# A change to a kernel

A Trainium2 kernel in raw Bass. Each change is traced through the code before it is run; then its result is given, and at the end why.

## The inputs

From the reference program:

~~~python
D_MODEL = 1024
BATCH = 1
SEQ = 512
DEPTH = 2
EPS = 1e-6
A_WIDTH = 256
A_GROUPS = 4
A_GROUP_DIM = A_WIDTH // A_GROUPS
A_CHUNK = 128
MLA_HEADS = 8
Q_LORA = 384
KV_LORA = 256
QK_NOPE = 64
QK_ROPE = 32
V_DIM = 64
QK_DIM = QK_NOPE + QK_ROPE
ROPE_THETA = 10000.0
Q_BLOCK = 128
POOL_WINDOWS = (2, 4, 8, 16)
C_WIDTH = 256
C_GROUP = C_WIDTH // len(POOL_WINDOWS)
N_BRANCH = 3
SPLITS = (A_WIDTH, 2 * A_WIDTH, 2 * A_WIDTH + Q_LORA, 2 * A_WIDTH + Q_LORA + KV_LORA,
          2 * A_WIDTH + Q_LORA + KV_LORA + QK_ROPE,
          2 * A_WIDTH + Q_LORA + KV_LORA + QK_ROPE + C_WIDTH)
IN_COLS = SPLITS[-1] + N_BRANCH * D_MODEL
PEER_HEADS = 8
N_KEYS = 128
N_EXPERTS = N_KEYS * N_KEYS
PEER_DKEY = 256
PEER_HALF = PEER_DKEY // 2
PEER_TOPK = 16
PEER_BLOCK = 128
kernel_name = "hybrid_gated_mixers_peer_trunk"
_drawn_inputs = setup_inputs
def setup_inputs(seed: int = 0) -> dict:
    key = jax.random.key(seed)
    ks = jax.random.split(key, 24)
    f32 = jnp.float32
    nrm = lambda k, shape, s: jax.random.normal(k, shape, f32) * s
    L, D = DEPTH, D_MODEL
    x = nrm(ks[0], (BATCH, SEQ, D), 1.0)
    c = nrm(ks[1], (BATCH, D), 1.0)
    offs = jax.random.randint(ks[2], (BATCH, 1), 0, 4096, dtype=jnp.int32)
    positions = (offs + jnp.arange(SEQ, dtype=jnp.int32)[None, :]).astype(jnp.int32)
    return {
        "x": x,
        "c": c,
        "positions": positions,
        "w_mod": nrm(ks[3], (L, D, 6 * D), 0.5 * D ** -0.5),
        "b_mod": nrm(ks[4], (L, 6 * D), 0.02),
        "w_in": nrm(ks[5], (L, D, IN_COLS), D ** -0.5),
        "w_s": nrm(ks[6], (L, A_GROUPS, A_CHUNK, A_CHUNK), A_CHUNK ** -0.5),
        "b_s": 1.0 + nrm(ks[7], (L, A_GROUPS, A_CHUNK), 0.02),
        "q_norm": 1.0 + nrm(ks[8], (L, Q_LORA), 0.02),
        "w_uq": nrm(ks[9], (L, Q_LORA, MLA_HEADS * QK_DIM), Q_LORA ** -0.5),
        "kv_norm": 1.0 + nrm(ks[10], (L, KV_LORA), 0.02),
        "w_ukv": nrm(ks[11], (L, KV_LORA, MLA_HEADS * (QK_NOPE + V_DIM)), KV_LORA ** -0.5),
        "w_pool": nrm(ks[12], (L, len(POOL_WINDOWS), C_GROUP, C_GROUP), C_GROUP ** -0.5),
        "pool_scale": 1.0 + nrm(ks[13], (L, C_WIDTH), 0.02),
        "w_a": nrm(ks[14], (L, A_WIDTH, D), A_WIDTH ** -0.5),
        "w_b": nrm(ks[15], (L, MLA_HEADS * V_DIM, D), (MLA_HEADS * V_DIM) ** -0.5),
        "w_c": nrm(ks[16], (L, C_WIDTH, D), C_WIDTH ** -0.5),
        "w_o": nrm(ks[17], (L, D, D), D ** -0.5),
        "w_pq": nrm(ks[18], (L, D, PEER_HEADS * PEER_DKEY), D ** -0.5),
        "sub_keys": nrm(ks[19], (L, PEER_HEADS, 2, N_KEYS, PEER_HALF), PEER_HALF ** -0.5),
        "u_tab": nrm(ks[20], (L, N_EXPERTS, D), D ** -0.5),
        "v_tab": nrm(ks[21], (L, N_EXPERTS, D), 0.5),
        "final_norm": 1.0 + nrm(ks[22], (D,), 0.02),
    }
def setup_inputs(seed=0):
    import zlib
    import numpy as np
    out = dict(_drawn_inputs(seed))
    spreads = {}
    factors = {'b_s': 7.287, 'q_norm': 8.0, 'kv_norm': 8.0, 'pool_scale': 6.129, 'final_norm': 2.831}
    for name, (base, spread) in spreads.items():
        noise = np.random.default_rng([zlib.crc32(name.encode()), seed]).standard_normal(out[name].shape)
        drawn = base * np.exp(spread * noise) if base else spread * noise
        out[name] = __import__('jax').numpy.asarray(drawn.astype(out[name].dtype))
    for name, factor in factors.items():
        out[name] = (out[name] * factor).astype(out[name].dtype)
    return out
~~~

## The kernel

This version passes the check below. Parts that the changes do not touch are left out, as marked.

~~~python
from concourse import bass, mybir
from concourse.alu_op_type import AluOpType as ALU
import numpy as np
ACT = mybir.ActivationFunctionType
AX = mybir.AxisListType.X
F32 = mybir.dt.float32
F32R = mybir.dt.float32r
I32 = mybir.dt.int32
U32 = mybir.dt.uint32
ds = bass.ds
P = 128
DEPTH = 2
D = 1024
KC = D // P
S = 512
TT = S // P
EPS = 1e-6
HEADS, NOPE, ROPE, VD = 8, 64, 32, 64
QK = NOPE + ROPE
HALF = ROPE // 2
Q_LORA, KV_LORA = 384, 256
WINDOWS = (2, 4, 8, 16)
SCALE = 1.0 / float(np.sqrt(QK))
NEG = -3.0e38
PH, TOPK, NKEYS = 8, 16, 128
TB = 32
NTB = S // TB
AG = 4
N_MOD = 6 * KC
MOD_FIRST = 2 * KC
N_IN = 36
P_KR, P_ZV, P_ZU, P_ZP, P_GATE = 5, 6, 8, 10, 12
T_U = 6
N_T = PH * (2 + T_U)
REST = 8
BLK_U = 4
M_ABC = N_IN
M_WO = M_ABC + KC
M_T = M_WO + KC
M_R1 = M_T + N_T
M_G = M_R1 + REST
M_R2 = M_G + NTB * BLK_U
M_V = M_R2 + REST
M_ALL = M_V + P
A_R1 = PH * T_U
A_G = A_R1 + REST
A_R2 = A_G + NTB * BLK_U
N_BANKED = M_V // 2
RAW, RING = 4, 4
LEAD = 2
def order_of_panels():
    order = [("mod", i) for i in range(MOD_FIRST)]
    for p in range(N_IN):
        order.append(("m", p))
        if MOD_FIRST + p < N_MOD:
            order.append(("mod", MOD_FIRST + p))
    order += [("m", m) for m in range(M_ABC, M_T)]
    return order
ORDER = order_of_panels()
N_HEAD = len(ORDER)
RAW_ALL = N_HEAD + M_ALL - M_T
assert RAW_ALL % RAW == 0 and N_HEAD % RAW == 0 and M_T % RING == 0 and M_ALL % RING == 0
RAW_USES = RAW_ALL // RAW
RAW_OF = {what: n for n, what in enumerate(ORDER)}
# ... lines 65 to 101 left out
STEPS = mixer_steps()
class Chain:
    def __init__(self, eng, sem, per_layer):
        self.eng, self.sem, self.per_layer = eng, sem, per_layer
        self.layer, self.base, self.n = 0, 0, 0
    def start(self, layer):
        self.layer, self.base, self.n = layer * self.per_layer, 0, 0
    def mark(self, ins):
        ins.then_inc(self.sem, 1)
        self.n += 1
    def wait(self):
        self.eng.wait_ge(self.sem, self.layer + self.base + self.n)
    def link(self, ins):
        self.mark(ins)
        self.wait()
    def enter(self, i, count):
        self.outer, self.inner, self.count = self.base, self.n, count
        self.base, self.n = i * count + (self.base + self.n), 0
    def leave(self, times):
        assert self.n == self.count, (self.n, self.count)
        self.base, self.n = self.outer, self.inner + times * self.count
DVE_CHAIN = 647
def build_trunk(nc, xT, cT, pos, freq, bands, w_mod, b_mod, w_in, w_sT, b_s, qkv_gain, w_uq, w_ukv,
                w_pool, pool_scale, w_abc, w_o, w_pq, keysT, uT_tab, v_tab, fin_gain, out, dve_chain):
    gate_d = nc.dram_tensor("gate_spill", [3 * KC, P, S], F32, kind="Internal").ap()
    h_d = nc.dram_tensor("expert_spill", [P, P, S], F32, kind="Internal").ap()
    g_d = nc.dram_tensor("weight_spill", [P // AG, P, NTB, AG * TB], F32, kind="Internal").ap()
    top_of = [nc.sbuf_base + -nc.sbuf_base % 32]
    def sb(name, shape, dt=F32, at=None):
        size = 4 * int(np.prod(shape[1:]))
        size += -size % 32
        off = top_of[0] if at is None else at
        if at is None:
            top_of[0] += size
        return nc.alloc_sbuf_tensor_at(name, shape, dt, offset=off)
    x_sb = sb("x_sb", [P, KC, S])
    mov = sb("mov", [P, 2, KC, S], F32R)
    raw = sb("raw", [P, RAW, KC, P])
    whl = sb("whl", [P, RING, 2, KC, P], F32R)
    mod = sb("mod_cols", [P, N_MOD])
    bmod = sb("bmod", [P, N_MOD])
    c_sb = sb("c_sb", [P, KC])
    c_sig = sb("c_sig", [P, KC])
    c_act = sb("c_act", [P, KC])
    fin = sb("fin", [P, KC])
    ident = sb("ident", [P, P])
    ones = sb("ones", [P, P])
    causal = sb("causal", [P, P])
    zeros = sb("zeros", [P, P], F32R)
# ... lines 151 to 156 left out
    bn6 = sb("bn6", [P, TT, 6])
    bn2 = sb("bn2", [P, TT, 2])
    lnr = sb("lnr", [P, TT])
    mx = sb("mx", [P, 2])
    nmx = sb("nmx", [P, 2])
    rsum = sb("rsum", [P, 2])
    rinv = sb("rinv", [P, 2])
    sq = sb("sq", [P, 2, S])
    root = sb("root", [P, S])
    ht = sb("ht", [P, 2, S])
    free = top_of[0]
    qT = sb("qT", [P, HEADS, S])
    kT = sb("kT", [P, HEADS, S])
    mrg = sb("mrg", [P, 2, KC, S], F32R, at=free)
# ... lines 171 to 173 left out
    ukv = sb("ukv", [P, 2, HEADS * (NOPE + VD)], at=y_at)
    tok = sb("tok", [P, 2, HEADS, QK], at=y_at + 8192)
    lat_at = top_of[0]
# ... lines 177 to 189 left out
    pr = sb("pr", [P, 2, S], at=pv_at)
    prT = sb("prT", [P, 2, S], at=pv_at + 4096)
    wpl = sb("wpl", [P, 2, 64])
    ytmp = sb("ytmp", [P, 2, S])
    assert top_of[0] <= nc.sbuf_usable_end, top_of[0]
    top_of[0] = free
    hst = sb("hst", [P, 2, S])
    topv = sb("topv", [P, TT, PH, TOPK])
# ... lines 198 to 220 left out
    top_of[0] = pick_at
# ... lines 222 to 227 left out
    top_of[0] = pick_at + 2 * 4 * NTB * AG * TB
# ... lines 229 to 235 left out
    ang = sb("ang", [P, TT, HALF], at=free + 256)
    turns = sb("turns", [P, TT, HALF], at=free + 512)
    over = sb("over", [P, TT, HALF], at=free + 768)
    ps = nc.alloc_psum_tensor("ps", [P, 8, S], F32)
    sem = nc.alloc_semaphore
    raw_in = [sem(f"raw_in{i}") for i in range(RAW)]
    hi_done, lo_done, gemm_done = sem("hi_done"), sem("lo_done"), sem("gemm_done")
    mod_done = sem("mod_done")
    bank_free = [sem("bank0_free"), sem("bank1_free")]
    start_in, consts_made, rope_made = sem("start_in"), sem("consts_made"), sem("rope_made")
    c_ready = sem("c_ready")
    params_in, mid_in, keys_in = sem("params_in"), sem("mid_in"), sem("keys_in")
    ws_masked = sem("ws_masked")
    sq_ready, sq_used, ssq_done = sem("sq_ready"), sem("sq_used"), sem("ssq_done")
    root_ready, rstd_ready = sem("root_ready"), sem("rstd_ready")
    t_ready, t_hi, mov_ready = sem("t_ready"), sem("t_hi"), sem("mov_ready")
    lat_norm = sem("lat_norm")
    ln_var, ln_root, ln_ready = sem("ln_var"), sem("ln_root"), sem("ln_ready")
    proj_ready, tok_act, tok_dve = sem("proj_ready"), sem("tok_act"), sem("tok_dve")
    turn_ready, turn_act, turn_dve = sem("turn_ready"), sem("turn_act"), sem("turn_dve")
    side_ready, side_out = sem("side_ready"), sem("side_out")
# ... lines 257 to 262 left out
    merged, merged_hi, merged_lo = sem("merged"), sem("merged_hi"), sem("merged_lo")
# ... lines 264 to 272 left out
    v_done, x_added = sem("v_done"), sem("x_added")
    out_ready, out_done = sem("out_ready"), sem("out_done")
    dve_step, setup_step = sem("dve_step"), sem("setup_step")
    def raw_n(m):
        return RAW_OF[("m", m)] if m < M_T else N_HEAD + m - M_T
    def wait_raw(eng, l, m, more=0):
        n = raw_n(m)
        eng.wait_ge(raw_in[n % RAW], l * (16 * RAW_USES) + more * (16 // RAW) + 16 * (n // RAW + 1))
    def split_hi(act, l, m, more=0):
        wait_raw(act, l, m, more)
        act.wait_ge(gemm_done, 1 + l * M_ALL + more + max(m - RING + 1, 0))
        nc.scalar.copy(whl[:, m % RING, 0], raw[:, raw_n(m) % RAW]).then_inc(hi_done, 1)
    def banked(m, l, more_half=0):
        return bank_free[m % 2], 1 + l * N_BANKED + more_half + m // 2 + 1
    def split_lo(dve, l, m, more=0):
        dve.wait_ge(hi_done, l * M_ALL + more + m + 1)
        nc.vector.tensor_tensor(whl[:, m % RING, 1], raw[:, raw_n(m) % RAW],
                                whl[:, m % RING, 0].bitcast(F32), ALU.subtract).then_inc(lo_done, 1)
    def gemm(pe, l, m, src=mov, more=0, more_half=0):
        pe.wait_ge(lo_done, 1 + l * M_ALL + more + m + 1)
        pe.wait_ge(bank_free[m % 2], 1 + l * N_BANKED + more_half + m // 2)
        w = whl[:, m % RING]
        for k in range(KC):
            nc.tensor.matmul(ps[:, m % 2], w[:, 0, k], src[:, 0, k], start=(k == 0), stop=False)
            nc.tensor.matmul(ps[:, m % 2], w[:, 0, k], src[:, 1, k], start=False, stop=False)
            mm = nc.tensor.matmul(ps[:, m % 2], w[:, 1, k], src[:, 0, k], start=False, stop=(k == KC - 1))
        mm.then_inc(gemm_done, 1)
    def gemm_tokens(pe, l, m, cols):
        pe.wait_ge(lo_done, 1 + l * M_ALL + m + 1)
        pe.wait_ge(bank_free[m % 2], 1 + l * N_BANKED + m // 2)
        w = whl[:, m % RING]
        for t in range(TT):
            o = ps[:, m % 2, t * P:t * P + cols]
            for k in range(KC):
                hi, lo = mov[:, 0, k, t * P:(t + 1) * P], mov[:, 1, k, t * P:(t + 1) * P]
                nc.tensor.matmul(o, hi, w[:, 0, k, :cols], start=(k == 0), stop=False)
                nc.tensor.matmul(o, hi, w[:, 1, k, :cols], start=False, stop=False)
                mm = nc.tensor.matmul(o, lo, w[:, 0, k, :cols], start=False, stop=(k == KC - 1))
        mm.then_inc(gemm_done, 1)
    def mod_product(pe, l, i):
        n = RAW_OF[("mod", i)]
        pe.wait_ge(raw_in[n % RAW], l * (16 * RAW_USES) + 16 * (n // RAW + 1))
        for k in range(KC):
            mm = nc.tensor.matmul(ps[:, 7, i:i + 1], raw[:, n % RAW, k], c_act[:, k:k + 1],
                                  start=(k == 0), stop=(k == KC - 1))
        mm.then_inc(mod_done, 1)
    SQ_H1, SQ_LAT, SQ_H2, SQ_ALL = 0, KC, KC + 5, 2 * KC + 5
    def square(act, l, q, src):
        act.wait_ge(sq_used, 1 + l * SQ_ALL + max(q - 1, 0))
        nc.scalar.activation(sq[:, q % 2], src, ACT.Square).then_inc(sq_ready, 1)
    def sum_squares(pe, l, q, bank, first, last):
        pe.wait_ge(sq_ready, l * SQ_ALL + q + 1)
        mm = nc.tensor.matmul(ps[:, bank], ones[:], sq[:, q % 2], start=first, stop=last)
        mm.then_inc(sq_used, 1)
        return mm
    def rstd(dve, l, k):
        dve.wait_ge(root_ready, l * 4 + k + 1)
        nc.vector.reciprocal(root[:], root[:]).then_inc(rstd_ready, 1)
    SSQ_BANK = (2, 2, 3, 2)
    def take_root(act, l, k, width):
        act.wait_ge(sq_used, 1 + l * SQ_ALL + (SQ_H1 + KC, SQ_LAT + 3, SQ_LAT + 5, SQ_ALL)[k])
        if k == 2:
            act.wait_ge(lat_norm, l * 5 + 3)
        elif k:
            act.wait_ge(mov_ready, l * (3 * KC) + (KC, None, 2 * KC)[k - 1])
        nc.scalar.activation(root[:], ps[:, SSQ_BANK[k]], ACT.Sqrt, bias=eps[:], scale=1.0 / width
                             ).then_inc(root_ready, 1)
    def settle(eng):
        eng.nop(nofuse=True)
    block = nc.Block()
    block.__enter__()
    primed = [gemm_done, lo_done, *bank_free, sq_used, x_added, tok_act, tok_dve, turn_act, turn_dve, side_out,
              exp_ready, prT_ready, y_ready, pt_ready, score_ready, score_used, stage_ready, gmm_done]
    @block.sync
    def _(sp):
        for signal in primed:
            sp.sem_inc(signal, 1)
        def load(l, n, src, freed=None):
            slot = n % RAW
            if freed is None:
                if n < RAW:
                    sp.wait_ge(lo_done, 1 + l * M_ALL)
                else:
                    kind, i = ORDER[n - RAW]
                    if kind == "mod":
                        sp.wait_ge(mod_done, l * N_MOD + i + 1)
                    else:
                        sp.wait_ge(lo_done, 1 + l * M_ALL + i + 1)
            sp.dma_start(raw[:, slot], src).then_inc(raw_in[slot], 16)
        def panel(table, at):
            return table[ds(at, 1)].rearrange("o p (k c) -> p (o k) c", k=KC)
        with sp.Fori(0, DEPTH) as l:
            for n, (kind, i) in enumerate(ORDER):
                if kind == "mod":
                    src = panel(w_mod, l * N_MOD + i)
                elif i < M_ABC:
                    src = panel(w_in, l * N_IN + i)
                elif i < M_WO:
                    src = panel(w_abc, l * KC + (i - M_ABC))
                else:
                    src = panel(w_o, l * KC + (i - M_WO))
                load(l, n, src)
            settle(sp)
            with sp.Fori(0, PH) as h:
                for j in range(2 + T_U):
                    src = panel(w_pq, l * 2 * PH + h * 2 + j) if j < 2 else \
                        panel(uT_tab, l * P + h * T_U + (j - 2))
                    sp.wait_ge(lo_done, 1 + l * M_ALL + h * (2 + T_U) + (M_T + j - RAW + 1))
                    load(l, N_HEAD + j, src, freed=True)
            def run(first_m, first_a, times, table):
                settle(sp)
                with sp.Fori(0, times) as i:
                    for j in range(4):
                        sp.wait_ge(lo_done, 1 + l * M_ALL + i * 4 + (first_m + j - RAW + 1))
                        load(l, raw_n(first_m + j), panel(table, l * P + i * 4 + (first_a + j)), freed=True)
            run(M_R1, A_R1, (M_V - M_R1) // 4, uT_tab)
            run(M_V, 0, P // 4, v_tab)
    N_START, N_PARAMS, N_MID = 5, 6, 3
    @block.gpsimd
    def _(pool):
        pool.dma_start(c_sb[:], cT).then_inc(start_in, 16)
        pool.dma_start(x_sb[:], xT).then_inc(start_in, 16)
        pool.dma_start(pos_i[:], pos).then_inc(start_in, 16)
        pool.dma_start(frq[:], freq).then_inc(start_in, 16)
# ... lines 397 to 412 left out
            pool.dma_start(g_d[half, 0:1, 0, :16], ones[0:1, :16]).then_inc(stage_out[half], 16)
        with pool.Fori(0, DEPTH) as l:
            pool.wait_ge(rope_made, 1)
            pool.wait_ge(x_added, 1 + l * KC)
            one = lambda t: t[ds(l, 1)].rearrange("o p n -> p (o n)")
            pool.dma_start(bmod[:], one(b_mod)).then_inc(params_in, 16)
            pool.dma_start(gain[:], one(qkv_gain)).then_inc(params_in, 16)
            pool.dma_start(uq[:].rearrange("p a b -> p (a b)"), one(w_uq)).then_inc(params_in, 16)
            pool.dma_start(ukv[:].rearrange("p a b -> p (a b)"), one(w_ukv)).then_inc(params_in, 16)
            pool.dma_start(pscale[:], one(pool_scale)).then_inc(params_in, 16)
            pool.dma_start(wpl[:].rearrange("p a b -> p (a b)"), one(w_pool)).then_inc(params_in, 16)
            for j in range(3 * KC):
                if j == 0:
                    pool.wait_ge(proj_ready, l * 2 * TT + 2 * TT)
                    settle(pool)
# ... lines 428 to 450 left out
            def store_h(a, more, slot, m, more_m):
                pool.wait_ge(*banked(m, l, more_m))
                settle(pool)
                pool.dma_start(h_d[ds(more + a, 1)].rearrange("o p t -> p (o t)"), hst[:, slot]
                               ).then_inc(h_out[slot], 16)
# ... lines 456 to 481 left out
            def load_g(half, block_at):
                settle(pool)
                pool.dma_start(gt[:, half].rearrange("p b a t -> p (b a t)"),
                               g_d[ds(block_at, 1)].rearrange("o p b x -> p (o b x)")).then_inc(gt_in[half], 16)
            def load_h(slot, a):
                settle(pool)
                pool.dma_start(hin[:, slot], h_d[ds(a, 1)].rearrange("o p t -> p (o t)")).then_inc(hin_in[slot], 16)
            for half in range(2):
                load_g(half, half)
            for j in range(4):
                load_h(j, j)
            settle(pool)
            with pool.Fori(0, P // 8 - 1) as i:
                for half in range(2):
                    for j in range(4):
                        pool.wait_ge(w_ready, l * P + i * 8 + (half * 4 + j + 1))
                        load_h(j, i * 8 + (half * 4 + j + 4))
                    load_g(half, i * 2 + (half + 2))
            for j in range(4):
                pool.wait_ge(w_ready, l * P + (P - 8 + j + 1))
                load_h(j, P - 4 + j)
        pool.wait_ge(out_ready, KC)
# ... lines 504 to 506 left out
    @block.tensor
    def _(pe):
        pe.wait_ge(consts_made, 2)
        pe.wait_ge(c_ready, 2)
        with pe.Fori(0, DEPTH) as l:
            pe.wait_ge(x_added, 1 + l * KC)
            for q in range(KC):
                sum_squares(pe, l, SQ_H1 + q, 2, q == 0, q == KC - 1)
            for i in range(MOD_FIRST):
                mod_product(pe, l, i)
            pe.wait_ge(mov_ready, l * 3 * KC + KC)
            for kind, i in STEPS:
                if kind == "panel":
                    if MOD_FIRST + i < N_MOD:
                        mod_product(pe, l, MOD_FIRST + i)
                    if i == P_KR or P_ZV <= i < P_ZU or P_ZP <= i < P_GATE:
                        gemm_tokens(pe, l, i, ROPE if i == P_KR else P)
                    else:
                        gemm(pe, l, i)
                elif kind == "ssq":
                    if i == 0:
                        pe.wait_ge(root_ready, l * 4 + 1)
# ... lines 529 to 636 left out
                    mm = nc.tensor.matmul(o, w[:, 1, k], mov[:, 0, k], start=False, stop=last)
                mm.then_inc(gemm_done, 1)
            for i in range(KC):
                if i == 0:
                    pe.wait_ge(merged_lo, l * KC + KC)
                gemm(pe, l, M_WO + i, src=mrg)
            for q in range(KC):
                if q == 0:
                    pe.wait_ge(merged, l * KC + KC)
                sum_squares(pe, l, SQ_H2 + q, 2, q == 0, q == KC - 1)
            pe.wait_ge(mov_ready, l * 3 * KC + 3 * KC)
            settle(pe)
            with pe.Fori(0, PH) as h:
                for j in range(2 + T_U):
                    m = M_T + j
                    gemm(pe, l, m, more=h * (2 + T_U), more_half=h * ((2 + T_U) // 2))
                    if j in (2, 3):
                        side = j - 2
                        if side == 0:
# ... lines 656 to 664 left out
            def experts(first_m, times):
                settle(pe)
                with pe.Fori(0, times) as i:
                    for j in range(4):
                        gemm(pe, l, first_m + j, more=i * 4, more_half=i * 2)
# ... lines 670 to 714 left out
                    mm.then_inc(gemm_done, 1)
            for c in range(KC):
                nc.tensor.matmul(ps[:, c], zeros[:], mov[:, 0, 0], start=False, stop=True).then_inc(v_done, 1)
        pe.wait_ge(x_added, 1 + DEPTH * KC)
        for q in range(KC):
            sum_squares(pe, DEPTH, q, 2, q == 0, q == KC - 1)
    @block.scalar
    def _(act):
        act.wait_ge(start_in, 16 * N_START)
        nc.scalar.activation(c_sig[:], c_sb[:], ACT.Sigmoid).then_inc(c_ready, 1)
        act.wait_ge(rope_made, 1)
        nc.scalar.activation(sin[:], ang[:], ACT.Sin)
        nc.scalar.activation(cos[:], over[:], ACT.Sin).then_inc(rope_made, 1)
        def norm_h(l, which):
            for q in range(KC):
                square(act, l, (SQ_H1, SQ_H2)[which] + q, x_sb[:, q])
            take_root(act, l, 3 * which, D)
            if not which:
                for m in range(LEAD):
                    split_hi(act, l, m)
            sh = (0, 3 * KC)[which]
            for c in range(KC):
                act.wait_ge(t_ready, l * 2 * KC + which * KC + c + 1)
                nc.scalar.activation(mov[:, 0, c], ht[:, c % 2], ACT.Identity, bias=mod[:, sh + c:sh + c + 1]
                                     ).then_inc(t_hi, 1)
        with act.Fori(0, DEPTH) as l:
            act.wait_ge(consts_made, 2)
            act.wait_ge(x_added, 1 + l * KC)
            norm_h(l, 0)
            for kind, i in STEPS:
                if kind == "panel":
# ... lines 746 to 814 left out
                nc.scalar.copy(mrg[:, 0, i], ytmp[:, i % 2]).then_inc(merged_hi, 1)
            for i in range(KC):
                split_hi(act, l, M_WO + i + LEAD)
            act.wait_ge(*banked(M_T - 2, l))
            act.wait_ge(*banked(M_T - 1, l))
            norm_h(l, 1)
            def post_u(a, more, m, more_m):
                act.wait_ge(gemm_done, 1 + l * M_ALL + more_m + m + 1)
                act.wait_ge(h_out[a % 2], 16 + l * (8 * P) + more * 8 + 16 * (a // 2))
                nc.scalar.activation(hst[:, a % 2], ps[:, m % 2], ACT.Gelu_apprx_tanh
                                     ).then_inc(bank_free[m % 2], 1)
# ... lines 826 to 836 left out
            def experts(first_m, first_a, times):
                settle(act)
                with act.Fori(0, times) as i:
                    for j in range(4):
                        split_hi(act, l, first_m + j + LEAD, i * 4)
                        post_u(first_a + j, i * 4, first_m + j, i * 4)
# ... lines 843 to 867 left out
                    split_hi(act, l, M_V + j + LEAD, i * 4)
            for j in range(RING - LEAD):
                split_hi(act, l, M_ALL - (RING - LEAD) + j)
        act.wait_ge(x_added, 1 + DEPTH * KC)
        for q in range(KC):
            square(act, DEPTH, q, x_sb[:, q])
        take_root(act, DEPTH, 0, D)
    @block.vector
    def _(dve):
        chain = Chain(dve, dve_step, dve_chain)
        dve.wait_ge(start_in, 16 * N_START)
        dve.wait_ge(c_ready, 1)
        nc.vector.tensor_tensor(c_act[:], c_sb[:], c_sig[:], ALU.mult).then_inc(c_ready, 1)
        setup = Chain(dve, setup_step, 0)
        setup.link(nc.vector.tensor_copy(pos_f[:], pos_i[:]))
        for t in range(TT):
# ... lines 884 to 895 left out
        setup.link(nc.vector.tensor_tensor(over[:], over[:], turns[:], ALU.add))
        setup.link(nc.vector.tensor_scalar(over[:], over[:], below, -below, ALU.min, ALU.max))
        nc.vector.tensor_scalar(ang[:], ang[:], below, -below, ALU.min, ALU.max).then_inc(rope_made, 1)
        def norm_h(l, which):
            rstd(dve, l, 3 * which)
            dve.wait_ge(rstd_ready, l * 4 + 3 * which + 1)
            if not which:
                for m in range(LEAD):
                    split_lo(dve, l, m)
            sh, sc = (0, 3 * KC)[which], (KC, 4 * KC)[which]
            for c in range(KC + 1):
                if c < KC:
                    n = which * KC + c
                    if c >= 2:
                        dve.wait_ge(mov_ready, l * 3 * KC + (0, 2 * KC)[which] + c - 1)
                    nc.vector.scalar_tensor_tensor(ht[:, c % 2], x_sb[:, c], mod[:, sc + c:sc + c + 1], root[:],
                                                   ALU.mult, ALU.mult).then_inc(t_ready, 1)
                if c:
                    n = which * KC + c - 1
                    dve.wait_ge(t_hi, l * 2 * KC + n + 1)
                    nc.vector.scalar_tensor_tensor(mov[:, 1, c - 1], ht[:, (c - 1) % 2],
                                                   mod[:, sh + c - 1:sh + c], mov[:, 0, c - 1].bitcast(F32),
                                                   ALU.add, ALU.subtract).then_inc(mov_ready, 1)
        with dve.Fori(0, DEPTH) as l:
            chain.start(l)
            dve.wait_ge(params_in, l * (16 * N_PARAMS) + 16 * N_PARAMS)
            dve.wait_ge(mod_done, l * N_MOD + MOD_FIRST)
            chain.link(nc.vector.tensor_tensor(mod[:, :MOD_FIRST], ps[:, 7, :MOD_FIRST], bmod[:, :MOD_FIRST], ALU.add))
            chain.link(nc.vector.tensor_scalar(mod[:, KC:2 * KC], mod[:, KC:2 * KC], 1.0, None, ALU.add))
            norm_h(l, 0)
            for kind, i in STEPS:
                if kind == "panel":
# ... lines 928 to 940 left out
                        for t in range(TT):
                            last = nc.vector.bn_aggr(bn2[:, t], bn6[:, t])
                        last.then_inc(ln_var, 1)
                    if i == N_MOD - MOD_FIRST:
                        dve.wait_ge(mod_done, l * N_MOD + N_MOD)
                        chain.link(nc.vector.tensor_tensor(mod[:, MOD_FIRST:], ps[:, 7, MOD_FIRST:N_MOD],
                                                           bmod[:, MOD_FIRST:], ALU.add))
                        chain.link(nc.vector.tensor_scalar(mod[:, 4 * KC:5 * KC], mod[:, 4 * KC:5 * KC], 1.0, None,
                                                           ALU.add))
# ... lines 950 to 1131 left out
                def key_of(side):
                    e3 = eq[:].rearrange("p t k r -> p (t k) r")
                    chain.link(nc.vector.tensor_tensor(
                        e3, abf[:, side].rearrange("p t k -> p (t k)").unsqueeze(2).to_broadcast([P, TT * TOPK, TOPK]),
                        iota[:, :TOPK].unsqueeze(1).to_broadcast([P, TT * TOPK, TOPK]), ALU.is_equal))
                    chain.link(nc.vector.tensor_tensor(
                        eq[:], eq[:], i12[:, :, side].unsqueeze(2).to_broadcast([P, TT, TOPK, TOPK]), ALU.mult))
                    chain.link(nc.vector.tensor_reduce(
                        (sel1, sel2)[side][:, :, ds(h, 1)].rearrange("p t o k -> p t (o k)"), eq[:], AX, ALU.add))
# ... lines 1141 to 1151 left out
            def experts(first_m, times):
                settle(dve)
                with dve.Fori(0, times) as i:
                    for j in range(4):
                        split_lo(dve, l, first_m + j + LEAD, i * 4)
# ... lines 1157 to 1192 left out
            def sum_panels(i, last=False):
                for j in range(8):
                    dve.wait_ge(gt_in[j // 4], l * (2 * P) + i * 16 + 16)
                    dve.wait_ge(hin_in[j % 4], l * (4 * P) + i * 32 + 16 * (j // 4 + 1))
                    chain.link(nc.vector.tensor_tensor(
                        wgt[:, j % 2].rearrange("p (b t) -> p b t", t=TB),
                        hin[:, j % 4].rearrange("p (b t) -> p b t", t=TB), gt[:, j // 4, :, j % 4], ALU.mult))
                    dve.wait_ge(gemm_done, 1 + l * M_ALL + i * 8 + (M_V + j - 1))
                    chain.link(nc.vector.tensor_copy(wgthl[:, j % 2, 0], wgt[:, j % 2]))
                    nc.vector.tensor_tensor(wgthl[:, j % 2, 1], wgt[:, j % 2], wgthl[:, j % 2, 0].bitcast(F32),
                                            ALU.subtract).then_inc(w_ready, 1)
                    if not last or j < 8 - LEAD:
                        split_lo(dve, l, M_V + j + LEAD, i * 8)
            settle(dve)
            with dve.Fori(0, P // 8 - 1) as i:
                chain.enter(i, 16)
                sum_panels(i)
            chain.leave(P // 8 - 1)
            sum_panels(P // 8 - 1, last=True)
            for c in range(KC):
                dve.wait_ge(v_done, l * KC + c + 1)
                nc.vector.scalar_tensor_tensor(x_sb[:, c], ps[:, c], mod[:, 5 * KC + c:5 * KC + c + 1], x_sb[:, c],
                                               ALU.mult, ALU.add).then_inc(x_added, 1)
# ... lines 1216 to 1225 left out
def _constants():
    freq = (1.0 / (10000.0 ** (np.arange(0, ROPE, 2, dtype=np.float32) / ROPE))).astype(np.float32)
    s, t = np.arange(P)[:, None], np.arange(P)[None, :]
    band = np.zeros((P, 12, P), np.float32)
    for g, w in enumerate(WINDOWS):
        near = (s <= t) & (s > t - w)
        band[:, g] = near / np.float32(w) - (s == t)
        band[:, 4 + g] = (s > t + P - w) / np.float32(w)
        band[:, 8 + g] = near / np.minimum(t + 1, w).astype(np.float32) - (s == t)
    return np.ascontiguousarray(np.broadcast_to(freq, (P, HALF))), band
def _panels(w):
    l, r, c = w.shape
    return np.ascontiguousarray(w.reshape(l, r // P, P, c // P, P).transpose(0, 3, 2, 1, 4)).reshape(l * (c // P), P, r)
def _columns(v):
    return np.ascontiguousarray(np.swapaxes(v.reshape(v.shape[:-1] + (v.shape[-1] // P, P)), -1, -2))
def _rows(w):
    l, r, c = w.shape
    return np.ascontiguousarray(w.reshape(l, r // P, P, c).transpose(0, 2, 1, 3)).reshape(l, P, -1)
def kernel(**inputs):
# ... lines 1245 to 1247 left out
    L = DEPTH
    freq, band = _constants()
    w = a["w_in"]
    at = np.cumsum([0, 256, 256, Q_LORA, KV_LORA, ROPE, 256, 3 * D])
    zu, zv, cq, ckv, kr, zp, zg = (w[:, :, at[i]:at[i + 1]] for i in range(7))
    zg = zg.reshape(L, D, 3, KC, P).transpose(0, 1, 3, 2, 4).reshape(L, D, 3 * D)
    w_in = np.concatenate([cq, ckv, kr, np.zeros((L, D, P - ROPE), w.dtype), zv, zu, zp, zg], axis=2)
    host = {
        "xT": np.ascontiguousarray(a["x"][0].T.reshape(KC, P, S).transpose(1, 0, 2)),
        "cT": _columns(a["c"][0]),
        "pos": np.ascontiguousarray(a["positions"][0].reshape(TT, P).T),
        "freq": freq,
        "bands": band,
        "w_mod": _panels(a["w_mod"]),
        "b_mod": _columns(a["b_mod"]),
        "w_in": _panels(w_in),
        "w_sT": np.ascontiguousarray(a["w_s"].transpose(0, 3, 1, 2)).reshape(L, P, -1),
# ... lines 1265 to 1279 left out
    args = {k: nc.dram_tensor(f"in_{k}", v.shape, mybir.dt.from_np(v.dtype), kind="ExternalInput").ap()
            for k, v in host.items()}
    args["out"] = nc.dram_tensor("out_x", (P, KC, S), F32, kind="ExternalOutput").ap()
    build_trunk(nc, dve_chain=DVE_CHAIN, **args)
# ... lines 1284 to 1287 left out
~~~

## The check

Each version is built for the chip and then run in the instruction-level simulator with its race detector on. The run must end, and the outputs must be finite and agree with the reference within bounds. A version can fail by a data race, a semaphore race, a deadlock, NaN or inf, wrong values, a read of memory that it has not written, or a refusal by the build. The simulator fills memory that was never written with NaN and refuses most reads of bytes that still belong to an earlier tile.

## Change 1, to the kernel above

~~~diff
--- before.py
+++ after.py
@@ -28,6 +28,7 @@
 AG = 4
 N_MOD = 6 * KC
 MOD_FIRST = 2 * KC
+N_MODX = N_MOD - MOD_FIRST
 N_IN = 36
 P_KR, P_ZV, P_ZU, P_ZP, P_GATE = 5, 6, 8, 10, 12
 T_U = 6
@@ -49,10 +50,10 @@
 RAW, RING = 4, 4
 LEAD = 2
 def order_of_panels():
-    order = [("mod", i) for i in range(MOD_FIRST)]
+    order = []
     for p in range(N_IN):
         order.append(("m", p))
-        if MOD_FIRST + p < N_MOD:
+        if p < N_MODX:
             order.append(("mod", MOD_FIRST + p))
     order += [("m", m) for m in range(M_ABC, M_T)]
     return order
@@ -120,8 +121,8 @@
     def leave(self, times):
         assert self.n == self.count, (self.n, self.count)
         self.base, self.n = self.outer, self.inner + times * self.count
-DVE_CHAIN = 647
-def build_trunk(nc, xT, cT, pos, freq, bands, w_mod, b_mod, w_in, w_sT, b_s, qkv_gain, w_uq, w_ukv,
+DVE_CHAIN = 663
+def build_trunk(nc, xT, c, pos, freq, bands, w_mod, b_mod, w_in, w_sT, b_s, qkv_gain, w_uq, w_ukv,
                 w_pool, pool_scale, w_abc, w_o, w_pq, keysT, uT_tab, v_tab, fin_gain, out, dve_chain):
     gate_d = nc.dram_tensor("gate_spill", [3 * KC, P, S], F32, kind="Internal").ap()
     h_d = nc.dram_tensor("expert_spill", [P, P, S], F32, kind="Internal").ap()
@@ -140,9 +141,7 @@
     whl = sb("whl", [P, RING, 2, KC, P], F32R)
     mod = sb("mod_cols", [P, N_MOD])
     bmod = sb("bmod", [P, N_MOD])
-    c_sb = sb("c_sb", [P, KC])
-    c_sig = sb("c_sig", [P, KC])
-    c_act = sb("c_act", [P, KC])
+    c_act = sb("c_act", [P, D])
     fin = sb("fin", [P, KC])
     ident = sb("ident", [P, P])
     ones = sb("ones", [P, P])
@@ -157,13 +156,13 @@
     bn6 = sb("bn6", [P, TT, 6])
     bn2 = sb("bn2", [P, TT, 2])
     lnr = sb("lnr", [P, TT])
+    mcol = sb("mcol", [P, 1])
     mx = sb("mx", [P, 2])
     nmx = sb("nmx", [P, 2])
     rsum = sb("rsum", [P, 2])
     rinv = sb("rinv", [P, 2])
     sq = sb("sq", [P, 2, S])
     root = sb("root", [P, S])
-    ht = sb("ht", [P, 2, S])
     free = top_of[0]
     qT = sb("qT", [P, HEADS, S])
     kT = sb("kT", [P, HEADS, S])
@@ -190,7 +189,9 @@
     pr = sb("pr", [P, 2, S], at=pv_at)
     prT = sb("prT", [P, 2, S], at=pv_at + 4096)
     wpl = sb("wpl", [P, 2, 64])
+    ht_at = top_of[0]
     ytmp = sb("ytmp", [P, 2, S])
+    ht = sb("ht", [P, 2, S], at=ht_at)
     assert top_of[0] <= nc.sbuf_usable_end, top_of[0]
     top_of[0] = free
     hst = sb("hst", [P, 2, S])
@@ -236,11 +237,16 @@
     ang = sb("ang", [P, TT, HALF], at=free + 256)
     turns = sb("turns", [P, TT, HALF], at=free + 512)
     over = sb("over", [P, TT, HALF], at=free + 768)
+    c_sig = sb("c_sig", [P, D], at=free + 2048)
+    mod0 = sb("mod0", [P, 4, D], at=free + 4 * D + 2048)
+    assert free + 4 * D + 2048 + 16 * D <= lat_at
+    modv = sb("modv", [P, D], at=free)
     ps = nc.alloc_psum_tensor("ps", [P, 8, S], F32)
     sem = nc.alloc_semaphore
     raw_in = [sem(f"raw_in{i}") for i in range(RAW)]
     hi_done, lo_done, gemm_done = sem("hi_done"), sem("lo_done"), sem("gemm_done")
-    mod_done = sem("mod_done")
+    mod_done, mod0_done, modv_done, modv_in = sem("mod_done"), sem("mod0_done"), sem("modv_done"), sem("modv_in")
+    mod0_in = [sem(f"mod0_in{i}") for i in range(4)]
     bank_free = [sem("bank0_free"), sem("bank1_free")]
     start_in, consts_made, rope_made = sem("start_in"), sem("consts_made"), sem("rope_made")
     c_ready = sem("c_ready")
@@ -288,11 +294,13 @@
         dve.wait_ge(hi_done, l * M_ALL + more + m + 1)
         nc.vector.tensor_tensor(whl[:, m % RING, 1], raw[:, raw_n(m) % RAW],
                                 whl[:, m % RING, 0].bitcast(F32), ALU.subtract).then_inc(lo_done, 1)
-    def gemm(pe, l, m, src=mov, more=0, more_half=0):
+    def gemm(pe, l, m, src=mov, more=0, more_half=0, rows=None):
         pe.wait_ge(lo_done, 1 + l * M_ALL + more + m + 1)
         pe.wait_ge(bank_free[m % 2], 1 + l * N_BANKED + more_half + m // 2)
         w = whl[:, m % RING]
         for k in range(KC):
+            if rows:
+                pe.wait_ge(rows[0], rows[1] + k + 1)
             nc.tensor.matmul(ps[:, m % 2], w[:, 0, k], src[:, 0, k], start=(k == 0), stop=False)
             nc.tensor.matmul(ps[:, m % 2], w[:, 0, k], src[:, 1, k], start=False, stop=False)
             mm = nc.tensor.matmul(ps[:, m % 2], w[:, 1, k], src[:, 0, k], start=False, stop=(k == KC - 1))
@@ -309,13 +317,9 @@
                 nc.tensor.matmul(o, hi, w[:, 1, k, :cols], start=False, stop=False)
                 mm = nc.tensor.matmul(o, lo, w[:, 0, k, :cols], start=False, stop=(k == KC - 1))
         mm.then_inc(gemm_done, 1)
-    def mod_product(pe, l, i):
-        n = RAW_OF[("mod", i)]
-        pe.wait_ge(raw_in[n % RAW], l * (16 * RAW_USES) + 16 * (n // RAW + 1))
-        for k in range(KC):
-            mm = nc.tensor.matmul(ps[:, 7, i:i + 1], raw[:, n % RAW, k], c_act[:, k:k + 1],
-                                  start=(k == 0), stop=(k == KC - 1))
-        mm.then_inc(mod_done, 1)
+    def mod_column(column, panel, signal):
+        nc.vector.tensor_tensor_reduce(panel, panel, c_act[:], 1.0, 0.0, ALU.mult, ALU.add, column
+                                       ).then_inc(signal, 1)
     SQ_H1, SQ_LAT, SQ_H2, SQ_ALL = 0, KC, KC + 5, 2 * KC + 5
     def square(act, l, q, src):
         act.wait_ge(sq_used, 1 + l * SQ_ALL + max(q - 1, 0))
@@ -341,12 +345,15 @@
         eng.nop(nofuse=True)
     block = nc.Block()
     block.__enter__()
-    primed = [gemm_done, lo_done, *bank_free, sq_used, x_added, tok_act, tok_dve, turn_act, turn_dve, side_out,
+    primed = [gemm_done, lo_done, *bank_free, sq_used, tok_act, tok_dve, turn_act, turn_dve, side_out,
               exp_ready, prT_ready, y_ready, pt_ready, score_ready, score_used, stage_ready, gmm_done]
+    N_START, N_PARAMS, N_MID = 5, 6, 3
     @block.sync
     def _(sp):
         for signal in primed:
             sp.sem_inc(signal, 1)
+        sp.wait_ge(start_in, 16 * N_START)
+        sp.sem_inc(x_added, KC)
         def load(l, n, src, freed=None):
             slot = n % RAW
             if freed is None:
@@ -355,16 +362,20 @@
                 else:
                     kind, i = ORDER[n - RAW]
                     if kind == "mod":
-                        sp.wait_ge(mod_done, l * N_MOD + i + 1)
+                        sp.wait_ge(mod_done, l * N_MODX + i - MOD_FIRST + 1)
                     else:
                         sp.wait_ge(lo_done, 1 + l * M_ALL + i + 1)
             sp.dma_start(raw[:, slot], src).then_inc(raw_in[slot], 16)
         def panel(table, at):
             return table[ds(at, 1)].rearrange("o p (k c) -> p (o k) c", k=KC)
+        for i in range(MOD_FIRST):
+            if i >= 4:
+                sp.wait_ge(mod0_done, i - 3)
+            sp.dma_start(mod0[:, i % 4], w_mod[i]).then_inc(mod0_in[i % 4], 16)
         with sp.Fori(0, DEPTH) as l:
             for n, (kind, i) in enumerate(ORDER):
                 if kind == "mod":
-                    src = panel(w_mod, l * N_MOD + i)
+                    src = w_mod[ds(l * N_MOD + i, 1)].rearrange("o p (k c) -> p (o k) c", k=KC)
                 elif i < M_ABC:
                     src = panel(w_in, l * N_IN + i)
                 elif i < M_WO:
@@ -387,10 +398,9 @@
                         load(l, raw_n(first_m + j), panel(table, l * P + i * 4 + (first_a + j)), freed=True)
             run(M_R1, A_R1, (M_V - M_R1) // 4, uT_tab)
             run(M_V, 0, P // 4, v_tab)
-    N_START, N_PARAMS, N_MID = 5, 6, 3
     @block.gpsimd
     def _(pool):
-        pool.dma_start(c_sb[:], cT).then_inc(start_in, 16)
+        pool.dma_start(c_act[:], c.to_broadcast([P, D])).then_inc(start_in, 16)
         pool.dma_start(x_sb[:], xT).then_inc(start_in, 16)
         pool.dma_start(pos_i[:], pos).then_inc(start_in, 16)
         pool.dma_start(frq[:], freq).then_inc(start_in, 16)
@@ -413,14 +423,15 @@
             pool.dma_start(g_d[half, 0:1, 0, :16], ones[0:1, :16]).then_inc(stage_out[half], 16)
         with pool.Fori(0, DEPTH) as l:
             pool.wait_ge(rope_made, 1)
-            pool.wait_ge(x_added, 1 + l * KC)
             one = lambda t: t[ds(l, 1)].rearrange("o p n -> p (o n)")
             pool.dma_start(bmod[:], one(b_mod)).then_inc(params_in, 16)
             pool.dma_start(gain[:], one(qkv_gain)).then_inc(params_in, 16)
             pool.dma_start(uq[:].rearrange("p a b -> p (a b)"), one(w_uq)).then_inc(params_in, 16)
-            pool.dma_start(ukv[:].rearrange("p a b -> p (a b)"), one(w_ukv)).then_inc(params_in, 16)
             pool.dma_start(pscale[:], one(pool_scale)).then_inc(params_in, 16)
             pool.dma_start(wpl[:].rearrange("p a b -> p (a b)"), one(w_pool)).then_inc(params_in, 16)
+            pool.wait_ge(x_added, l * KC + KC)
+            settle(pool)
+            pool.dma_start(ukv[:].rearrange("p a b -> p (a b)"), one(w_ukv)).then_inc(params_in, 16)
             for j in range(3 * KC):
                 if j == 0:
                     pool.wait_ge(proj_ready, l * 2 * TT + 2 * TT)
@@ -486,10 +497,15 @@
             def load_h(slot, a):
                 settle(pool)
                 pool.dma_start(hin[:, slot], h_d[ds(a, 1)].rearrange("o p t -> p (o t)")).then_inc(hin_in[slot], 16)
+            def load_mod(i):
+                settle(pool)
+                pool.dma_start(modv[:], w_mod[ds((l + 1) * N_MOD + i, 1)].rearrange("o p k -> p (o k)")
+                               ).then_inc(modv_in, 16)
             for half in range(2):
                 load_g(half, half)
             for j in range(4):
                 load_h(j, j)
+            load_mod(0)
             settle(pool)
             with pool.Fori(0, P // 8 - 1) as i:
                 for half in range(2):
@@ -497,6 +513,8 @@
                         pool.wait_ge(w_ready, l * P + i * 8 + (half * 4 + j + 1))
                         load_h(j, i * 8 + (half * 4 + j + 4))
                     load_g(half, i * 2 + (half + 2))
+                pool.wait_ge(modv_done, l * MOD_FIRST + i + 1)
+                load_mod(i + 1)
             for j in range(4):
                 pool.wait_ge(w_ready, l * P + (P - 8 + j + 1))
                 load_h(j, P - 4 + j)
@@ -507,22 +525,18 @@
     @block.tensor
     def _(pe):
         pe.wait_ge(consts_made, 2)
-        pe.wait_ge(c_ready, 2)
         with pe.Fori(0, DEPTH) as l:
-            pe.wait_ge(x_added, 1 + l * KC)
             for q in range(KC):
+                if q == 0:
+                    pe.wait_ge(x_added, l * KC + 3)
                 sum_squares(pe, l, SQ_H1 + q, 2, q == 0, q == KC - 1)
-            for i in range(MOD_FIRST):
-                mod_product(pe, l, i)
-            pe.wait_ge(mov_ready, l * 3 * KC + KC)
+            pe.wait_ge(x_added, l * KC + KC)
             for kind, i in STEPS:
                 if kind == "panel":
-                    if MOD_FIRST + i < N_MOD:
-                        mod_product(pe, l, MOD_FIRST + i)
                     if i == P_KR or P_ZV <= i < P_ZU or P_ZP <= i < P_GATE:
                         gemm_tokens(pe, l, i, ROPE if i == P_KR else P)
                     else:
-                        gemm(pe, l, i)
+                        gemm(pe, l, i, rows=(mov_ready, l * 3 * KC) if i == 0 else None)
                 elif kind == "ssq":
                     if i == 0:
                         pe.wait_ge(root_ready, l * 4 + 1)
@@ -637,19 +651,18 @@
                     mm = nc.tensor.matmul(o, w[:, 1, k], mov[:, 0, k], start=False, stop=last)
                 mm.then_inc(gemm_done, 1)
             for i in range(KC):
-                if i == 0:
-                    pe.wait_ge(merged_lo, l * KC + KC)
-                gemm(pe, l, M_WO + i, src=mrg)
-            for q in range(KC):
-                if q == 0:
+                gemm(pe, l, M_WO + i, src=mrg, rows=(merged_lo, l * KC) if i == 0 else None)
+                if i == 1:
                     pe.wait_ge(merged, l * KC + KC)
-                sum_squares(pe, l, SQ_H2 + q, 2, q == 0, q == KC - 1)
-            pe.wait_ge(mov_ready, l * 3 * KC + 3 * KC)
+                if i:
+                    sum_squares(pe, l, SQ_H2 + i - 1, 2, i == 1, False)
+            sum_squares(pe, l, SQ_H2 + KC - 1, 2, False, True)
             settle(pe)
             with pe.Fori(0, PH) as h:
                 for j in range(2 + T_U):
                     m = M_T + j
-                    gemm(pe, l, m, more=h * (2 + T_U), more_half=h * ((2 + T_U) // 2))
+                    gemm(pe, l, m, more=h * (2 + T_U), more_half=h * ((2 + T_U) // 2),
+                         rows=None if j else (mov_ready, l * 3 * KC + 2 * KC))
                     if j in (2, 3):
                         side = j - 2
                         if side == 0:
@@ -715,19 +728,20 @@
                     mm.then_inc(gemm_done, 1)
             for c in range(KC):
                 nc.tensor.matmul(ps[:, c], zeros[:], mov[:, 0, 0], start=False, stop=True).then_inc(v_done, 1)
-        pe.wait_ge(x_added, 1 + DEPTH * KC)
+        pe.wait_ge(x_added, DEPTH * KC + 3)
         for q in range(KC):
             sum_squares(pe, DEPTH, q, 2, q == 0, q == KC - 1)
     @block.scalar
     def _(act):
         act.wait_ge(start_in, 16 * N_START)
-        nc.scalar.activation(c_sig[:], c_sb[:], ACT.Sigmoid).then_inc(c_ready, 1)
+        nc.scalar.activation(c_sig[:], c_act[:], ACT.Sigmoid).then_inc(c_ready, 1)
         act.wait_ge(rope_made, 1)
         nc.scalar.activation(sin[:], ang[:], ACT.Sin)
         nc.scalar.activation(cos[:], over[:], ACT.Sin).then_inc(rope_made, 1)
         def norm_h(l, which):
-            for q in range(KC):
-                square(act, l, (SQ_H1, SQ_H2)[which] + q, x_sb[:, q])
+            for q in range(KC if which == 0 else 0):
+                act.wait_ge(x_added, l * KC + q + 1)
+                square(act, l, SQ_H1 + q, x_sb[:, q])
             take_root(act, l, 3 * which, D)
             if not which:
                 for m in range(LEAD):
@@ -739,7 +753,6 @@
                                      ).then_inc(t_hi, 1)
         with act.Fori(0, DEPTH) as l:
             act.wait_ge(consts_made, 2)
-            act.wait_ge(x_added, 1 + l * KC)
             norm_h(l, 0)
             for kind, i in STEPS:
                 if kind == "panel":
@@ -815,8 +828,8 @@
                 nc.scalar.copy(mrg[:, 0, i], ytmp[:, i % 2]).then_inc(merged_hi, 1)
             for i in range(KC):
                 split_hi(act, l, M_WO + i + LEAD)
-            act.wait_ge(*banked(M_T - 2, l))
-            act.wait_ge(*banked(M_T - 1, l))
+                act.wait_ge(*banked(M_WO + i, l))
+                square(act, l, SQ_H2 + i, x_sb[:, i])
             norm_h(l, 1)
             def post_u(a, more, m, more_m):
                 act.wait_ge(gemm_done, 1 + l * M_ALL + more_m + m + 1)
@@ -868,8 +881,8 @@
                     split_hi(act, l, M_V + j + LEAD, i * 4)
             for j in range(RING - LEAD):
                 split_hi(act, l, M_ALL - (RING - LEAD) + j)
-        act.wait_ge(x_added, 1 + DEPTH * KC)
         for q in range(KC):
+            act.wait_ge(x_added, DEPTH * KC + q + 1)
             square(act, DEPTH, q, x_sb[:, q])
         take_root(act, DEPTH, 0, D)
     @block.vector
@@ -877,7 +890,7 @@
         chain = Chain(dve, dve_step, dve_chain)
         dve.wait_ge(start_in, 16 * N_START)
         dve.wait_ge(c_ready, 1)
-        nc.vector.tensor_tensor(c_act[:], c_sb[:], c_sig[:], ALU.mult).then_inc(c_ready, 1)
+        nc.vector.tensor_tensor(c_act[:], c_act[:], c_sig[:], ALU.mult).then_inc(c_ready, 1)
         setup = Chain(dve, setup_step, 0)
         setup.link(nc.vector.tensor_copy(pos_f[:], pos_i[:]))
         for t in range(TT):
@@ -896,6 +909,11 @@
         setup.link(nc.vector.tensor_tensor(over[:], over[:], turns[:], ALU.add))
         setup.link(nc.vector.tensor_scalar(over[:], over[:], below, -below, ALU.min, ALU.max))
         nc.vector.tensor_scalar(ang[:], ang[:], below, -below, ALU.min, ALU.max).then_inc(rope_made, 1)
+        dve.wait_ge(c_ready, 2)
+        for i in range(MOD_FIRST):
+            dve.wait_ge(mod0_in[i % 4], 16 * (i // 4 + 1))
+            mod_column(mod[:, i:i + 1], mod0[:, i % 4], mod0_done)
+        dve.wait_ge(mod0_done, MOD_FIRST)
         def norm_h(l, which):
             rstd(dve, l, 3 * which)
             dve.wait_ge(rstd_ready, l * 4 + 3 * which + 1)
@@ -919,8 +937,7 @@
         with dve.Fori(0, DEPTH) as l:
             chain.start(l)
             dve.wait_ge(params_in, l * (16 * N_PARAMS) + 16 * N_PARAMS)
-            dve.wait_ge(mod_done, l * N_MOD + MOD_FIRST)
-            chain.link(nc.vector.tensor_tensor(mod[:, :MOD_FIRST], ps[:, 7, :MOD_FIRST], bmod[:, :MOD_FIRST], ALU.add))
+            chain.link(nc.vector.tensor_tensor(mod[:, :MOD_FIRST], mod[:, :MOD_FIRST], bmod[:, :MOD_FIRST], ALU.add))
             chain.link(nc.vector.tensor_scalar(mod[:, KC:2 * KC], mod[:, KC:2 * KC], 1.0, None, ALU.add))
             norm_h(l, 0)
             for kind, i in STEPS:
@@ -941,9 +958,14 @@
                         for t in range(TT):
                             last = nc.vector.bn_aggr(bn2[:, t], bn6[:, t])
                         last.then_inc(ln_var, 1)
-                    if i == N_MOD - MOD_FIRST:
-                        dve.wait_ge(mod_done, l * N_MOD + N_MOD)
-                        chain.link(nc.vector.tensor_tensor(mod[:, MOD_FIRST:], ps[:, 7, MOD_FIRST:N_MOD],
+                    if i < N_MODX:
+                        n = RAW_OF[("mod", MOD_FIRST + i)]
+                        dve.wait_ge(raw_in[n % RAW], l * (16 * RAW_USES) + 16 * (n // RAW + 1))
+                        mod_column(mod[:, MOD_FIRST + i:MOD_FIRST + i + 1],
+                                   raw[:, n % RAW].rearrange("p k c -> p (k c)"), mod_done)
+                    if i == N_MODX:
+                        dve.wait_ge(mod_done, l * N_MODX + N_MODX)
+                        chain.link(nc.vector.tensor_tensor(mod[:, MOD_FIRST:], mod[:, MOD_FIRST:],
                                                            bmod[:, MOD_FIRST:], ALU.add))
                         chain.link(nc.vector.tensor_scalar(mod[:, 4 * KC:5 * KC], mod[:, 4 * KC:5 * KC], 1.0, None,
                                                            ALU.add))
@@ -1203,9 +1225,15 @@
                                             ALU.subtract).then_inc(w_ready, 1)
                     if not last or j < 8 - LEAD:
                         split_lo(dve, l, M_V + j + LEAD, i * 8)
+                    if j == 4:
+                        dve.wait_ge(modv_in, l * (16 * MOD_FIRST) + i * 16 + 16)
+                        settle(dve)
+                        mod_column(mcol[:], modv[:], modv_done)
+                        dve.wait_ge(modv_done, l * MOD_FIRST + i + 1)
+                        chain.link(nc.vector.tensor_copy(mod[:, ds(i, 1)], mcol[:]))
             settle(dve)
             with dve.Fori(0, P // 8 - 1) as i:
-                chain.enter(i, 16)
+                chain.enter(i, 17)
                 sum_panels(i)
             chain.leave(P // 8 - 1)
             sum_panels(P // 8 - 1, last=True)
@@ -1254,11 +1282,12 @@
     w_in = np.concatenate([cq, ckv, kr, np.zeros((L, D, P - ROPE), w.dtype), zv, zu, zp, zg], axis=2)
     host = {
         "xT": np.ascontiguousarray(a["x"][0].T.reshape(KC, P, S).transpose(1, 0, 2)),
-        "cT": _columns(a["c"][0]),
+        "c": a["c"],
         "pos": np.ascontiguousarray(a["positions"][0].reshape(TT, P).T),
         "freq": freq,
         "bands": band,
-        "w_mod": _panels(a["w_mod"]),
+        "w_mod": np.concatenate([a["w_mod"].transpose(0, 2, 1).reshape(L * N_MOD, P, D),
+                                 np.zeros((MOD_FIRST, P, D), w.dtype)]),
         "b_mod": _columns(a["b_mod"]),
         "w_in": _panels(w_in),
         "w_sT": np.ascontiguousarray(a["w_s"].transpose(0, 3, 1, 2)).reshape(L, P, -1),
~~~

### Trace

1. Hunks in order.
 - Constants and ORDER: N_MODX = 48 - 16 = 32. The first 16 mod panels leave the raw ring, so N_HEAD goes from 100 to 84. DVE_CHAIN is 663.
 - SBUF: c_act becomes [P, D], mcol is new, and ht moves onto ytmp's address. c_sig, mod0 and modv overlay the region at `free`.
 - Semaphores: mod0_done, modv_done, modv_in and mod0_in[4] are added. x_added is no longer primed by 1; sync adds KC after start_in.
 - gemm gains `rows`. mod_product on PE (bank 7) becomes mod_column on VectorE.
 - sync: sixteen mod0 loads, and new raw waits.
 - gpsimd: c is broadcast, the parameter loads run before the x_added wait, ukv comes last, and load_mod is added.
 - tensor, scalar: per-chunk waits, and the second norm's squares are interleaved with the w_o gemms.
 - vector: mod columns at startup, in STEPS and in the V phase; chain.enter is 17.
 - host: w_mod is transposed with 16 zero panels appended.

2. Ring arithmetic. 84 % 4 = 0. M_ALL - M_T is unchanged, and RAW_ALL falls by 16, a multiple of 4, so the asserts hold. The order is m0, mod16, m1, mod17, m2 and so on. Load n=4 waits for lo of m0. Load n=5 waits `l * N_MODX + i - MOD_FIRST + 1` = 1 for mod16. n=7 waits for 2. Each wait covers the previous reader of its slot.

3. Can this ring deadlock? At panel i the lead split takes m(i+2), load n=2i+4. Sync must first pass n=2i+3, which needs mod16+(i-1) done, and that ran in panel i-1. mod16+i itself is n=2i+1, needing the column two panels back. At i=0 the loads are among the first four. At i=31, mod47 is n=63, waiting for the 30th column. At i=32, `dve.wait_ge(mod_done, l * N_MODX + N_MODX)` is met. The exact place of split_lo within a panel is left out, but either place closes.

4. Is mod_column legal and right? Its panel and c_act are SBUF fp32, both from partition 0, so both inputs start in one quadrant. It multiplies in place at matching elements; two tensor sources exclude the 2-port mode, so the split-half overlap hazard of the Trainium skill's Vector engine page does not arise. The accumulator goes to one column. Host panel l*48+i row p holds output i*128+p over all D inputs, so the column holds the same product as before. raw's `(k c)` view is 1024 contiguous values.

5. Startup. c has shape [1, D] and is broadcast into c_act on all partitions, counted by start_in. Scalar reads c_act for c_sig and signals 1; VectorE waits 1 before overwriting c_act, then waits c_ready 2 before the columns. The same-engine read has its wait.
 mod0 slot i%4: i=4 waits mod0_done 1, i=15 waits 12, each the slot's former use. The column waits `16 * (i // 4 + 1)` on its slot's own semaphore. `dve.wait_ge(mod0_done, MOD_FIRST)` precedes adding bmod.

6. Overlays. ang, turns and over end at free+1024; c_sig is free+2048 to +6144; mod0 is +6144 to +22528, inside qT and kT, checked against lat_at. qT and kT are written only after VectorE's first norm, hence after mod0_done. modv takes free to free+4096, exactly hst. Its first DMA follows load_h, which reads back expert_spill; the waits on h_out (lines 456-481) are left out, but those reads of h_d come in a loop that waits only on w_ready, so the stores need finishing before it. Scalar's hst write precedes its store. Nothing printed contradicts this.

7. Space. Persistent change: +4096 for c_act, -4096 for ht, -96 for the three small columns, +32 for mcol: 64 bytes smaller. The top falls.

8. ht over ytmp: does either outlive the other? norm_h(l,0) ends with the last mov_ready, and gemm 0 waits for all eight rows before any product can lead to ytmp. In norm_h(l,1), ht is written after rstd, hence after all squares and the w_o panels; scalar's ytmp copies precede these, and VectorE's subtraction is earlier on its own queue with later waits between. Whether keys or other peer buffers reach ht's address is not printed.

9. Parameters moved before x_added. In layer 1, bmod, gain, uq, pscale and wpl are loaded while layer 0's V products finish. Their layer 0 readers are long past. The layout question is whether uq or wpl overlaps hin, gt or wgt. wpl sits just below ytmp at the top of the mixer layout; uq's line is left out. ukv, which lies lower, keeps the wait for all of x. No conflict is shown. params_in still totals 6*16.

10. x_added. Sync adds 8 at once after the x load. At l=0 the waits 1..8 are met by it. At l=1, scalar waits 8+q+1, exactly VectorE's update of x_sb[:, q]. PE waits 8+3 before writing bank 2, when banks 0 to 2 have been read; VectorE may still read banks 3 to 7, which the Trainium skill's PSUM page calls free of collision. PE waits for 16 before gemm 0. At the end 16+3 and 16+q+1 match. No stale prime is counted.

11. w_o interleaving. Scalar at i: split_hi(M_WO+i+2), wait for panel i's evacuation, square i. PE: gemm i, then sum of square i-1. split_hi(i+2) needs gemm i-1. VectorE's split for i+2 needs only that split_hi. Panel i's evacuation needs gemm i, which needs lo of i, split two steps earlier. PE's sum 0 after gemm 1 needs evacuation 0. No cycle; the last sum follows the loop. sq slot q%2 is protected by sq_used. The original waited on the same bank_free signals for x, so the evacuation marks x updated. Start is set at i==1 only, stop on the final sum.

12. `rows` gemms. merged_lo per k follows hi and lo of chunk k, and the mov_ready bases l*24 and l*24+16 match the norm's own counts. In the PH loop the wait repeats and is already met.

13. V phase. VectorE at i, j=4 waits modv_in i*16+16. load_mod(0) precedes the loop, and load_mod(i+1) follows modv_done i+1. Pool's w_ready waits for trip i need only trip i of VectorE, so trips 0, 7 and 14 advance, and i=15 uses the load issued at trip 14. mcol is read after modv_done, and the copy is linked. Columns 0 to 15 are dead here; the x update uses 40 to 47. Layer 1 loads index 96+i up to 111 of 112, the zero panels.

14. Chain count: 16 links plus one copy is 17 per trip, 16 trips per layer: 647+16 = 663. leave's assertion holds.

15. No fault is found. The riskiest new accesses are the parameter loads before x_added and ht over ytmp. The second is closed by `dve.wait_ge(rstd_ready, l * 4 + 3 * which + 1)` behind the w_o work; the first depends on addresses partly left out. The forecast is a pass.

Verdict before the run: it passes the check (chance of passing: 77 in 100).

### Result

The version passed the check.

## Why change 1 passed

A near version failed with a data race:

~~~text
RaceCondition: Single-core race (core 0)
READ(mod_cols_53) without proper synchronization with prior op WRITE(mod_cols_53) which is DVE instruction #2328, but this READ is only synchronized with DVE instructions through #2327.
Prior Instruction I-7569 : DVE TensorTensor wait:S[params_in]>=R[DVE_tmp_7566] out=[dt.float32@mod_cols_53_set:[[48, 128], [1, 16]]] in=[dt.float32@mod_cols_53_set:[[48, 128], [1, 16]], dt.float32@bmod_54_set:[[48, 128], [1, 16]]] op=AluOpType.add  update:S[dve_step]++1
[cut]
~~~

From that version to this one:

~~~diff
--- before.py
+++ after.py
@@ -122,5 +122,5 @@
         assert self.n == self.count, (self.n, self.count)
         self.base, self.n = self.outer, self.inner + times * self.count
-DVE_CHAIN = 0
+DVE_CHAIN = 663
 def build_trunk(nc, xT, c, pos, freq, bands, w_mod, b_mod, w_in, w_sT, b_s, qkv_gain, w_uq, w_ukv,
                 w_pool, pool_scale, w_abc, w_o, w_pq, keysT, uT_tab, v_tab, fin_gain, out, dve_chain):
@@ -157,4 +157,5 @@
     bn2 = sb("bn2", [P, TT, 2])
     lnr = sb("lnr", [P, TT])
+    mcol = sb("mcol", [P, 1])
     mx = sb("mx", [P, 2])
     nmx = sb("nmx", [P, 2])
@@ -1228,12 +1229,13 @@
                         dve.wait_ge(modv_in, l * (16 * MOD_FIRST) + i * 16 + 16)
                         settle(dve)
-                        mod_column(mod[:, ds(i, 1)], modv[:], modv_done)
+                        mod_column(mcol[:], modv[:], modv_done)
+                        dve.wait_ge(modv_done, l * MOD_FIRST + i + 1)
+                        chain.link(nc.vector.tensor_copy(mod[:, ds(i, 1)], mcol[:]))
             settle(dve)
             with dve.Fori(0, P // 8 - 1) as i:
-                chain.enter(i, 16)
+                chain.enter(i, 17)
                 sum_panels(i)
             chain.leave(P // 8 - 1)
             sum_panels(P // 8 - 1, last=True)
-            dve.wait_ge(modv_done, l * MOD_FIRST + MOD_FIRST)
             for c in range(KC):
                 dve.wait_ge(v_done, l * KC + c + 1)
~~~

The place most easily broken is `Chain`. Its waits on `dve_step` are `self.layer + self.base + self.n`, with `self.layer = layer * self.per_layer`. `dve_step` keeps counting into layer 1, so `per_layer` must equal the links made in one layer. Each V trip now makes 8 × 2 + 1 = 17 links. `chain.enter(i, 17)` covers 15 trips and the last call adds 17 more, so the layer total rises by 16: 647 + 16 = 663, as `DVE_CHAIN = 663` says.

The near version has `DVE_CHAIN = 0`. Layer 0 is still exact, because its offset is 0 either way. In layer 1 the first link waits for 1, a count reached in layer 0, so the wait passes at once. The message names that first link's write, the TensorTensor of `mod[:, :MOD_FIRST]` with `bmod`, and a read synchronized only through #2327. The reader is likely the next `tensor_scalar` on `mod[:, KC:2 * KC]`; the message does not name it.

The deciding rule comes from the Trainium skill's VectorE page and the message: a read after a write on that engine, with no explicit drain between them, needs a semaphore. The counting comes from the code. A run with 663 but without the `mcol` copy is not run.

The trace in hindsight. Step 14 decided it: 17 links a trip, 16 trips, 663.

Step 11 is loose: "split_hi(i+2) needs gemm i-1" is not what `split_hi`'s own wait asks for. `gemm_done` starts at 1 and the wait is for `1 + ... + m - RING + 1`, so that wait covers gemms only through i-2; gemm i-1 is needed through the wait for panel i-1's evacuation, which stands before it in scalar's loop. No cycle follows either way.

Step 3 is inexact in "At i=0 the loads are among the first four". That holds for n=1 and n=3, but m2 is n=4 and waits for lo of m0, as step 2 says. `norm_h` splits m0 before the first panel, so the ring still closes.

Step 6 is false: "a loop that waits only on w_ready". The changed loop also waits on `modv_done`, and the first four `load_h` calls precede it.

Step 6 (hst free before `load_mod`), step 8 (peer buffers against ht), step 9 (uq's address) and step 11 (evacuation marks x updated) rest partly on left-out lines. The pass settles these for the simulator only, not for the chip.

To carry over. When links are added to a loop whose semaphore waits carry a per-layer offset, recount one layer's increments against that constant and test the second layer's first wait, since the first layer is right with any offset.
